# A change to a kernel

A Trainium2 kernel in Tile for eight cores. Each change is traced through the code before it is run; then its result is given, and at the end why.

## The inputs

From the reference program:

~~~python
D_MODEL = 2048
BATCH = 1
SEQ = 256
DEPTH = 1
D_MIX = D_MODEL
A_WIDTH = D_MIX // 2
A_HEADS = 8
A_HEAD_DIM = A_WIDTH // A_HEADS
IDX_HEADS = 16
IDX_DIM = 64
TOPK_MAX = 256
Q_BLOCK = 64
B_WIDTH = D_MIX - A_WIDTH
B_HEADS = 4
B_KEY_WIDTH = B_WIDTH // 2
B_DK = B_KEY_WIDTH // B_HEADS
B_DV = B_WIDTH // B_HEADS
GATE_RANK = 16
GATE_TEMP = 16.0
CHUNK = 64
NUM_BUCKETS = 32
MAX_DISTANCE = 128
EPS = 1e-6
IN_WIDTHS = (A_WIDTH, A_WIDTH, A_WIDTH, A_WIDTH,
             IDX_HEADS * IDX_DIM, IDX_DIM, IDX_HEADS,
             B_KEY_WIDTH, B_KEY_WIDTH, B_WIDTH, B_WIDTH,
             GATE_RANK)
IN_COLS = sum(IN_WIDTHS)
kernel_name = "hymba_dsa_gla_adaln_trunk"
_drawn_inputs = setup_float32
def setup_float32(seed: int = 0) -> dict:
    key = jax.random.key(0)
    ks = jax.random.split(key, 12)
    f32 = jnp.float32
    nrm = lambda k, shape, s: jax.random.normal(k, shape, f32) * s
    return {
        "x": nrm(ks[0], (BATCH, SEQ, D_MODEL), 1.0),
        "c": nrm(ks[1], (BATCH, D_MODEL), 1.0),
        "w_ada": nrm(ks[2], (DEPTH, D_MODEL, 3 * D_MODEL), 0.5 * D_MODEL ** -0.5),
        "b_ada": nrm(ks[3], (DEPTH, 3 * D_MODEL), 0.02),
        "norm_g": 1.0 + nrm(ks[4], (DEPTH, D_MODEL), 0.02),
        "w_in": nrm(ks[5], (DEPTH, D_MODEL, IN_COLS), D_MODEL ** -0.5),
        "w_alpha_up": nrm(ks[6], (DEPTH, GATE_RANK, B_KEY_WIDTH), GATE_RANK ** -0.5),
        "b_alpha": nrm(ks[7], (DEPTH, B_KEY_WIDTH), 0.02),
        "gla_g": 1.0 + nrm(ks[8], (DEPTH, B_DV), 0.02),
        "w_out": nrm(ks[9], (DEPTH, D_MIX, D_MODEL), D_MIX ** -0.5),
        "rel_bias": nrm(ks[10], (NUM_BUCKETS, A_HEADS), 0.5),
        "final_g": 1.0 + nrm(ks[11], (D_MODEL,), 0.02),
    }
def setup_float32(seed=0):
    import zlib
    import numpy as np
    out = dict(_drawn_inputs(seed))
    spreads = {}
    factors = {'b_ada': 3.811,
     'norm_g': 7.565,
     'b_alpha': 30.617,
     'gla_g': 33.376,
     'rel_bias': 3.618,
     'final_g': 8.644}
    for name, (base, spread) in spreads.items():
        noise = np.random.default_rng([zlib.crc32(name.encode()), seed]).standard_normal(out[name].shape)
        drawn = base * np.exp(spread * noise) if base else spread * noise
        out[name] = __import__('jax').numpy.asarray(drawn.astype(out[name].dtype))
    for name, factor in factors.items():
        out[name] = (out[name] * factor).astype(out[name].dtype)
    return out
def setup_inputs():
    return {k: jnp.asarray(v).astype(jnp.bfloat16) for k, v in setup_float32(0).items()}
~~~

## The kernel

This version passes the check below.

~~~python
import math
import numpy as np
from concourse import bass, mybir
from concourse import libnrt as L
BF = mybir.dt.bfloat16
F32 = mybir.dt.float32
SYNC = mybir.DependencyInfo(mybir.DependencyClass.Sync, mybir.DependencyReason.DATA)
ACT = mybir.ActivationFunctionType
OP = mybir.AluOpType
AX = mybir.AxisListType
GROUPS = [list(range(8))]
EIGHT = ("core_a", "core_b", "hbm")
NEG = -(2.0 ** 100)
TAKEN = -(2.0 ** 127)
CLAMP = 16.0 * 80.0
def input_shard_spec():
    return {
        "x": (None, None, EIGHT),
        "norm_g": (None, EIGHT),
        "w_alpha_up": (None, None, ("core_a", "core_b")),
        "b_alpha": (None, ("core_a", "core_b")),
        "gla_g": (None, "hbm"),
        "w_out": (None, None, EIGHT),
        "rel_bias": (None, EIGHT),
        "final_g": (EIGHT,),
    }
def bucket_bounds():
    d = np.arange(256)
    df = np.maximum(d, 1).astype(np.float32)
    large = 16 + (np.log(df / np.float32(16)) / np.float32(math.log(8.0)) * np.float32(16)).astype(np.int32)
    large = np.minimum(large, 31)
    return np.where(d < 16, d, large)
def onehot_table():
    b = bucket_bounds()
    t = np.zeros((33, 384), np.float32)
    for j in range(383):
        d = 255 - j
        if d >= 0:
            t[b[d], j] = 1.0
        else:
            t[32, j] = 1.0
    return t
def selection_table():
    t = np.zeros((128, 32), np.float32)
    for p in range(128):
        t[p, p % 32] = 1.0
    return t
def head_table():
    t = np.zeros((16, 16), np.float32)
    for c in range(4):
        for e in range(2):
            for g in range(2):
                t[4 * (2 * g + c // 2) + 2 * (c % 2) + e, 4 * c + 2 * g + e] = 1.0
    return t
def causal_table():
    t = np.where(np.arange(256)[None, :] <= np.arange(256)[:, None], 0.0, NEG).astype(np.float32)
    return t.reshape(2, 8, 16, 256).transpose(1, 0, 2, 3).reshape(256, 256).astype(mybir.dt.np(BF))
def decay_table():
    tri = np.zeros((128, 128), np.float32)
    for c in (0, 64):
        tri[c:c + 64, c:c + 64] = -np.triu(np.ones((64, 64)))
    mid, last = tri[:, [31, 95]], tri[:, [63, 127]]
    return np.concatenate([tri - np.repeat(mid, 64, axis=1), last - mid, last, mid], axis=1)
def packed_table():
    t = np.zeros((8, 128, 184), np.float32)
    t[:, :, 0:32] = selection_table()
    t[:, :, 32:166] = decay_table()
    t[:, 0:16, 166:182] = head_table()
    t[0::2, :, 182] = 128.0 ** -0.5
    t[1::2, :, 182] = 1.0
    for r in range(8):
        t[r, 2 * (r // 2):2 * (r // 2) + 2, 183] = 1.0 / 256.0
    return t.reshape(1024, 184)
def peer(arm, r):
    phys = L.logical_to_physical_core_id(arm.logical - arm.logical % 8 + r, arm.node_id_4)
    pa = L.PhysicalAddress.from_phys(phys, node_id=arm.node_id_4)
    return dict(pid=pa.pnc, routing_id=pa.rid, dma_engine_mask=L.get_dma_mask_from_physical(arm.pa.phys, phys))
def arrivals(arm, r):
    phys = L.logical_to_physical_core_id(arm.logical - arm.logical % 8 + r, arm.node_id_4)
    return L.get_dma_mask_from_physical(phys, arm.pa.phys).bit_count()
def kernel(tc, ins, outs):
    nc = tc.nc
    with (
        tc.sbuf_pool(name="sb", bufs=1) as sb,
        tc.tile_pool(name="ps", bufs=8, space=bass.MemoryType.PSUM) as ps,
        tc.tile_pool(name="dr", bufs=1, space=bass.MemoryType.DRAM) as dr,
    ):
        body(tc, nc, ins, outs[0], sb, ps, dr)
def body(tc, nc, ins, out, sb, ps, dr):
    pid = nc.sync.partition_id()
    pid_act = nc.scalar.partition_id()
    pid_ve = nc.vector.partition_id()
    par = pid % 2
    pair = pid // 2
    PE, DVE, ACTE, POOL, SP = (nc.tensor, nc.vector, nc.scalar, nc.gpsimd, nc.sync)
    onehot_d = nc.inline_tensor(onehot_table().astype(mybir.dt.np(BF)), name="onehot_tab")
    pack_d = nc.inline_tensor(packed_table(), name="pack_tab")
    causal_d = nc.inline_tensor(causal_table(), name="causal_tab")
    def bank(name):
        return ps.tile([128, 512], F32, name=name, tag="b")
    def bank16(name):
        return ps.tile([128, 1024], BF, name=name, tag="b")
    def tile(name, shape, dt=F32):
        return sb.tile(shape, dt, name=name)
    modc = tile("modc", [128, 4])
    hown = tile("hown", [128, 2, 256], BF)
    hT = [tile(f"hT{b}", [128, 8, 256], BF) for b in range(2)]
    ssx = tile("ssx", [128, 2])
    ssxall = tile("ssxall", [128, 8, 2])
    zst = tile("zst", [128, 8, 2, 2, 16])
    zq8 = tile("zq8", [128, 8, 64])
    ikst = tile("ikst", [128, 32])
    bast = tile("bast", [32, 32], BF)
    ikall = tile("ikall", [128, 8, 2, 16])
    baall = tile("baall", [32, 8, 2, 16], BF)
    zbst = tile("zbst", [128, 2, 256], BF)
    zrx = tile("zrx", [128, 2, 256], BF)
    wsl = tile("wsl", [128, 2, 96], BF)
    sp = tile("sp", [96, 8, 32])
    spall = tile("spall", [96, 8, 32])
    qk = tile("qk", [128, 2, 256], BF)
    vst = tile("vst", [128, 2, 256], BF)
    vv = tile("vv", [128, 2, 2, 128], BF)
    xst = tile("xst", [128, 2, 256], BF)
    qk = tile("qk", [128, 2, 256], BF)
    gg = tile("gg", [128, 2, 256])
    msk = tile("msk", [32, 256], BF)
    mall = tile("mall", [128, 2, 256], BF)
    ssrow = tile("ssrow", [1, 256], BF)
    ssall = tile("ssall", [8, 256], BF)
    mixb = tile("mixb", [128, 256], BF)
    mixball = tile("mixball", [128, 8, 256], BF)
    mixa = tile("mixa", [128, 2, 128], BF)
    mixaall = [tile(f"mixaall{t}", [128, 8, 128], BF) for t in range(2)]
    zall = [tile(f"zall{t}", [128, 8, 256], BF) for t in range(2)]
    zssall = [tile(f"zssall{t}", [128, 8]) for t in range(2)]
    shared = [t[:] for t in (ssxall, *hT, spall, zq8, ikall, baall, zrx, qk, vv, mall, ssall, mixball, *mixaall, *zall, *zssall)]
    E = mybir.EngineType
    with (
        tc.manual_schedule(engines={E.PE, E.DVE, E.Activation, E.Pool, E.SP}),
        tc.collective(replica_groups=GROUPS, shared_outs=shared, sems=20) as cc,
    ):
        (S_XS, S_H0, S_H1, S_WS, S_Z, S_ZB, S_X, S_V, S_M, S_SS, S_MB, S_MA0, S_MA1, S_O0, S_O1, S_Q0, S_Q1, S_IK, S_BA, LOC) = cc.sems
        sent = {r: 0 for r in range(8)}
        LINC = POOL.remote_dma_broadcast_local_sem_inc
        def bcast(dst, src, sem, **pat):
            for r in range(8):
                sent[r] += LINC
            return cc.remote_dma_broadcast_einops(dst, src, remote_sem=sem, local_sem=LOC, **pat)
        def exchange(sem, bufs, sends, wait=True):
            for arm in tc.SwitchCoreId([E.Pool], n=128):
                me = arm.logical % 8
                n = 0
                for r, dst, src in sends(me):
                    to = peer(arm, r)
                    cc.remote_dma(dst, src, remote_sem=sem, local_sem=LOC, **to)
                    n += to["dma_engine_mask"].bit_count()
                if arm.logical < 8:
                    sent[me] += n
                if wait:
                    arrived(arm, sem, bufs, sends)
        def arrived(arm, sem, bufs, sends):
            me = arm.logical % 8
            total = sum(arrivals(arm, s) for s in range(8) for r, _, _ in sends(s) if r == me)
            if total:
                cc.wait_inc(sem, total, acquire=bufs)
        def await_all(sem, bufs, sends):
            for arm in tc.SwitchCoreId([E.Pool], n=128):
                arrived(arm, sem, bufs, sends)
        flow = []
        def paced(inst, depth=5):
            if len(flow) >= depth:
                tc.add_manual_dep(inst.ins, flow[-depth], SYNC, reason="bounded number of loads in flight")
            flow.append(inst.ins.name)
        x_sb = tile("x_sb", [128, 2, 256], BF)
        crow = tile("crow", [16, 128], BF)
        brow = tile("brow", [1, 3, 256], BF)
        gcol = tile("gcol", [128, 2], BF)
        onehot = tile("onehot", [33, 384], BF)
        relb = tile("relb", [32, 1], BF)
        ACTE.dma_start(out=crow[:], in_=ins["c"][0].rearrange("(k p) -> k p", p=128))
        ACTE.dma_start(out=x_sb[:], in_=ins["x"][0].rearrange("(t p) d -> p t d", p=128))
        ACTE.preload_act_table_set("natural_log_exp_and_others")
        w_ada = ins["w_ada"][0].rearrange("(k p) c -> p k c", p=128)
        w_in = ins["w_in"][0].rearrange("(k p) c -> p k c", p=128)
        w_in_b = ins["w_in"][0].rearrange("(r b p) c -> p b r c", b=2, p=128)
        wss = tile("wss", [128, 16, 2, 256], BF)
        for kk in range(0, 16, 4):
            for j in range(2):
                paced(SP.dma_start(out=wss[:, kk:kk + 4, j, :],
                                   in_=w_ada[:, kk:kk + 4, bass.ds(pid * 256 + 2048 * j, 256)]), 5)
            if kk == 0:
                SP.dma_start(out=brow[:], in_=ins["b_ada"].rearrange("o (j c) -> o j c", j=3)[:, :, bass.ds(pid * 256, 256)])
            if kk == 4:
                SP.dma_start(out=gcol[:], in_=ins["norm_g"][0].rearrange("(k p) -> p k", p=128))
        SP.dma_start(out=wsl[:, :, 0:80], in_=w_in[:, bass.ds(pid * 2, 2), 5120:5200])
        SP.dma_start(out=wsl[:, :, 80:96], in_=w_in[:, bass.ds(pid * 2, 2), 8272:8288])
        ones = tile("ones", [128, 128], BF)
        DVE.memset(ones[:], 1.0)
        ones32 = tile("ones32", [128, 128])
        DVE.memset(ones32[:], 1.0)
        eps = tile("eps", [128, 1])
        DVE.memset(eps[:], 1e-6)
        qbias = tile("qbias", [128, 1])
        DVE.memset(qbias[:], -0.5 * math.log(128.0))
        ident = tile("ident", [128, 128], BF)
        POOL.affine_select(out=ident[:], in_=ones[:], pattern=[[-1, 128]], compare_op=OP.is_equal, fill=0.0,
                           base=0, channel_multiplier=1)
        relw = tile("relw", [33, 128], BF)
        POOL.memset(relw[:], NEG)
        walpha = tile("walpha", [33, 128], BF)
        POOL.memset(walpha[0:32], 0.0)
        ident32 = tile("ident32", [128, 128])
        DVE.tensor_copy(out=ident32[:], in_=ident[:])
        sq = tile("sq", [128, 2, 256], BF)
        for t in range(2):
            ACTE.activation(sq[:, t, :], x_sb[:, t, :], ACT.Square, accum_out=ssx[:, t:t + 1])
        cc.wait_inc(S_XS, bcast(ssxall[:], ssx[:], S_XS, repeat="R p f -> S p R f"), acquire=[ssxall[:]])
        for t in range(2):
            POOL.memset(zall[t][:], 0.0)
        wz, wx, wv, wy, wg, wo = (tile(n, [128, 16, 256], BF) for n in ("wz", "wx", "wv", "wy", "wg", "wo"))
        def load(dst, off, ks=(0, 4, 8, 12)):
            for k in ks:
                paced(SP.dma_start(out=dst[:, k:k + 4, :], in_=w_in_b[:, k // 8, k % 8:k % 8 + 4, bass.ds(off, 256)]))
        wz_off = pair * 256 + par * 1104 + 4096
        load(wz, wz_off, (0, 4, 8))
        csig = tile("csig", [16, 128])
        ACTE.activation(csig[:], crow[:], ACT.Exp, scale=-1.0)
        DVE.tensor_scalar(csig[:], csig[:], 1.0, None, OP.add)
        DVE.reciprocal(csig[:], csig[:])
        cact_r = tile("cact_r", [16, 128], BF)
        DVE.tensor_tensor(cact_r[:], csig[:], crow[:], OP.mult)
        pxt = bank16("pxt")
        for t in range(2):
            for b in range(2):
                PE.transpose(pxt[:, 256 * b + 128 * t:256 * b + 128 * (t + 1)], x_sb[:, t, 128 * b:128 * (b + 1)], ident[:])
        pcg = bank16("pcg")
        PE.transpose(pcg[:, 0:16], cact_r[:], ident[0:16, 0:16])
        cT = tile("cT", [128, 16], BF)
        DVE.tensor_copy(out=cT[:], in_=pcg[:, 0:16])
        pmod = bank("pmod")
        warm = bank("warm")
        def mod_cols(ks):
            for k in ks:
                for j in range(2):
                    for h in range(2):
                        c = 2 * j + h
                        PE.matmul(pmod[:, c:c + 1], lhsT=wss[:, k, j, 128 * h:128 * (h + 1)], rhs=cT[:, k:k + 1],
                                  start=(k == 0 and c == 0), stop=(k == 15 and c == 3))
                if k == 3:
                    for j in range(2):
                        for h in range(2):
                            PE.matmul(pmod[:, 2 * j + h:2 * j + h + 1], lhsT=brow[0:1, j, 128 * h:128 * (h + 1)],
                                      rhs=ones[0:1, 0:1], start=False, stop=False)
        def awake(n):
            for w in range(n):
                PE.matmul(warm[:], lhsT=wss[:, w, 0, 0:128], rhs=wss[:, w].rearrange("p a b -> p (a b)"), start=True, stop=True)
        mod_cols(range(0, 8))
        rsx = tile("rsx", [128, 2])
        rdg = tile("rdg", [128, 2, 128])
        rbc = tile("rbc", [128, 256])
        uT = tile("uT", [128, 2, 256])
        DVE.tensor_reduce(rsx[:], ssxall[:].rearrange("p r t -> p t r"), AX.X, OP.add)
        ACTE.activation(rsx[:], rsx[:], ACT.Ln, scale=1.0 / 2048, bias=eps[:, 0:1])
        ACTE.activation(rsx[:], rsx[:], ACT.Exp, scale=-0.5)
        for t in range(2):
            DVE.tensor_scalar(rdg[:, t, :], ident32[:], rsx[:, t:t + 1], None, OP.mult)
        prb = bank("prb")
        PE.matmul(prb[:, 0:256], lhsT=ones32[:], rhs=rdg[:].rearrange("p a b -> p (a b)"), start=True, stop=True)
        DVE.tensor_copy(out=rbc[:], in_=prb[:, 0:256])
        DVE.tensor_tensor(uT[:], pxt[:, 0:512].rearrange("p (b c) -> p b c", b=2),
                          rbc[:].unsqueeze(1).to_broadcast([128, 2, 256]), OP.mult)
        mod_cols(range(8, 12))
        awake(2)
        mod_cols(range(12, 16))
        DVE.scalar_tensor_tensor(out=modc[:, 0:2], in0=pmod[:, 2:4], scalar=1.0, in1=gcol[:], op0=OP.add, op1=OP.mult)
        DVE.tensor_copy(out=modc[:, 2:4], in_=pmod[:, 0:2])
        gates = {}
        def after(inst, gate):
            tc.add_manual_dep(inst.ins, gates[gate].ins.name, SYNC, reason="leave the queues to the exchange")
        DVE.tensor_scalar(hown[:, 0, :], uT[:, 0, :], modc[:, 0:1], modc[:, 2:3], OP.mult, OP.add)
        gates["h"] = ACTE.activation(hown[:, 1, :], uT[:, 1, :], ACT.Identity, bias=modc[:, 3:4], scale=modc[:, 1:2])
        for b in range(2):
            sem = (S_H0, S_H1)[b]
            cc.wait_inc(sem, bcast(hT[b][:], hown[:, b, :], sem, repeat="R p f -> S p R f"), acquire=[hT[b][:]])
        ACTE.dma_start(out=relb[:], in_=ins["rel_bias"][:, :])
        pack = tile("pack", [128, 184])
        causal = tile("causal", [32, 256], BF)
        glag = tile("glag", [128, 1], BF)
        fgb = tile("fgb", [128, 256], BF)
        ACTE.dma_start(out=onehot[:], in_=onehot_d[:, :])
        ACTE.dma_start(out=pack[:], in_=pack_d[bass.ds(pid_act * 128, 128), :])
        ACTE.dma_start(out=causal[:], in_=causal_d[bass.ds(pid_act * 32, 32), :])
        ACTE.dma_start(out=walpha[32:33, :], in_=ins["b_alpha"][:, :])
        ACTE.dma_start(out=glag[:], in_=ins["gla_g"].rearrange("o p -> p o"))
        ACTE.dma_start(out=walpha[16:32, :], in_=ins["w_alpha_up"][0])
        def by_rank(a):
            return a.rearrange("p (t r q) -> p r t q", t=2, r=8)
        awake(6)
        psm = bank("psm")
        for b in range(2):
            PE.matmul(psm[0:96, 0:256], lhsT=wsl[:, b, :], rhs=hown[:, b, :], start=(b == 0), stop=(b == 1))
        gates["s"] = DVE.tensor_copy(out=sp[:].rearrange("p r (t q) -> p r t q", t=2), in_=by_rank(psm[0:96, 0:256]))
        awake(1)
        cc.wait_inc(S_WS, bcast(spall[:], sp[:].rearrange("p r f -> p (r f)"), S_WS, rearrange="R p (S f) -> S p R f"), acquire=[spall[:]])
        POOL.tensor_copy(out=relw[0:32, :], in_=relb[:].to_broadcast([32, 128]))
        smc = tile("smc", [96, 32])
        DVE.tensor_reduce(smc[:], spall[:].rearrange("p r f -> p f r"), AX.X, OP.add)
        iwq = tile("iwq", [16, 32])
        for e in range(2):
            DVE.tensor_copy(out=ikst[64 * e:64 * (e + 1), :], in_=smc[0:64, :])
        DVE.tensor_copy(out=bast[:], in_=smc[64:96, :])
        DVE.tensor_copy(out=iwq[:], in_=smc[64:80, :])
        cc.wait_inc(S_IK, bcast(ikall[:].rearrange("p r t q -> p r (t q)"), ikst[:], S_IK, repeat="R p f -> S p R f"), acquire=[ikall[:]])
        cc.wait_inc(S_BA, bcast(baall[:].rearrange("p r t q -> p r (t q)"), bast[:], S_BA, repeat="R p f -> S p R f"), acquire=[baall[:]])
        sel, ntri, hsel, xscale = pack[:, 0:32], pack[:, 32:166], pack[0:16, 166:182], pack[:, 182:183]
        brep = tile("brep", [128, 384], BF)
        bd = dr.tile([128, 384], BF, name="bd")
        wv_off = pair * 256 + par * 4176 + 2048
        held = SP.dma_start(out=wz[:, 12:16, :], in_=w_in_b[:, 1, 4:8, bass.ds(wz_off, 256)])
        after(held, "h")
        paced(held)
        held = SP.dma_start(out=wv[:, 0:4, :], in_=w_in_b[:, 0, 0:4, bass.ds(wv_off, 256)])
        after(held, "s")
        paced(held)
        load(wv, wv_off, (4,))
        def hk(k):
            return hT[k // 8][:, k % 8, :]
        def columns(ps_of, w, js, ks):
            for k in ks:
                for j in js:
                    p, first, last = ps_of(j)
                    PE.matmul(p, lhsT=w[:, k, 128 * j:128 * (j + 1)], rhs=hk(k),
                              start=(k == 0 and first), stop=(k == 15 and last))
        pz = [bank("pz0"), bank("pz1")]
        z_of = lambda j: (pz[j][:, 0:256], True, True)
        columns(z_of, wz, (0, 1), range(0, 12))
        pb = bank("pb")
        PE.matmul(pb[:, 0:384], lhsT=relw[:], rhs=onehot[:], start=True, stop=True)
        columns(z_of, wz, (0, 1), range(12, 16))
        ACTE.copy(out=zst[:, :, 0], in_=by_rank(pz[0][:, 0:256]))
        gates["z"] = DVE.tensor_copy(out=zst[:, :, 1], in_=by_rank(pz[1][:, 0:256]))
        ACTE.copy(out=zbst[:, 0], in_=pz[0][:, 0:256])
        DVE.tensor_copy(out=zbst[:, 1], in_=pz[1][:, 0:256])
        ACTE.copy(out=brep[:], in_=pb[:, 0:384])
        baT = tile("baT", [33, 2, 8, 16], BF)
        POOL.memset(baT[32:33], 1.0)
        ACTE.copy(out=baT[0:32], in_=baall[:].rearrange("p r t q -> p t r q"))
        def zb_sends(me):
            p, i = me // 2, me % 2
            return [(2 * (2 * (p % 2) + j) + e, zrx[:, p // 2], zbst[:, j])
                    for j in range(2) for e in range(2)] if i == 1 else []
        cc.wait_inc(S_Z, bcast(zq8[:], zst[:].rearrange("p r j t q -> p (r j t q)"), S_Z, rearrange="R p (S f) -> S p R f"),
                    acquire=[zq8[:]])
        exchange(S_ZB, [zrx[:]], zb_sends)
        held = SP.dma_start(out=wv[:, 8:12, :], in_=w_in_b[:, 1, 0:4, bass.ds(wv_off, 256)])
        after(held, "z")
        paced(held)
        load(wv, wv_off, (12,))
        load(wx, pair * 256 + par * 1024)
        pv = bank("pv")
        def v_proj(ks):
            for k in ks:
                for t in range(2):
                    PE.matmul(pv[:, 256 * t:256 * (t + 1)], lhsT=hk(k)[:, 128 * t:128 * (t + 1)], rhs=wv[:, k, :],
                              start=(k == 0 and t == 0), stop=(k == 15 and t == 1))
        v_proj(range(0, 5))
        piw = bank("piw")
        for c in range(4):
            PE.matmul(piw[32 * c:32 * (c + 1), 0:4], lhsT=iwq[:], rhs=hsel[:, 4 * c:4 * (c + 1)],
                      start=True, stop=True)
        v_proj(range(5, 8))
        ppre = bank("ppre")
        for t in range(2):
            s = slice(128 * t, 128 * (t + 1))
            PE.matmul(ppre[:, s], lhsT=baT[:, t].rearrange("p r q -> p (r q)"), rhs=walpha[:], start=(t == 0), stop=(t == 1))
        meanw = tile("meanw", [8, 128], BF)
        zq = tile("zq", [128, 4, 64])
        DVE.tensor_copy(out=zq[:], in_=zq8[:].rearrange("p (a b) f -> p a b f", b=2)[:, :, 0, :])
        iwp = tile("iwp", [128, 4])
        DVE.tensor_copy(out=iwp[:], in_=piw[:, 0:4])
        selw = tile("selw", [128, 32])
        POOL.tensor_copy(out=meanw[:], in_=pack[0:8, 183:184].to_broadcast([8, 128]))
        DVE.tensor_scalar(selw[:], sel, iwp[:, 3:4], None, OP.mult)
        rl = tile("rl", [128, 4, 256])
        psc = [bank(f"psc{i}") for i in range(4)]
        for g in range(2):
            for e in range(2):
                PE.matmul(psc[2 * g + e][:, 0:256], lhsT=zq[64 * e:64 * (e + 1), 2 * g:2 * g + 2, :].rearrange("p a b -> p (a b)"),
                          rhs=ikall[64 * e:64 * (e + 1)].rearrange("p r t q -> p t r q"), start=True, stop=True)
        acc = tile("acc", [128, 256])
        DVE.tensor_scalar(acc[:], psc[0][:, 0:256], 0.0, iwp[:, 0:1], OP.max, OP.mult)
        for i in (1, 2, 3):
            ACTE.activation(rl[:, i, :], psc[i][:, 0:256], ACT.Relu)
            if i < 3:
                DVE.scalar_tensor_tensor(out=acc[:], in0=rl[:, i, :], scalar=iwp[:, i:i + 1], in1=acc[:], op0=OP.mult, op1=OP.add)
        v_proj(range(8, 10))
        psel = bank("psel")
        PE.matmul(psel[0:32, 0:256], lhsT=ident[0:32, 0:32], rhs=causal[:], start=True, stop=False)
        PE.matmul(psel[0:32, 0:256], lhsT=selw[:], rhs=rl[:, 3, :], start=False, stop=False)
        PE.matmul(psel[0:32, 0:256], lhsT=sel, rhs=acc[:], start=False, stop=True)
        v_proj(range(10, 13))
        la = tile("la", [128, 256])
        lr = tile("lr", [128, 256])
        lm = tile("lm", [128, 256])
        ACTE.activation(la[:], ppre[:, 0:256], ACT.Abs)
        ACTE.activation(la[:], la[:], ACT.Exp, scale=-1.0)
        ACTE.activation(lr[:], ppre[:, 0:256], ACT.Relu, scale=-1.0)
        ACTE.activation(la[:], la[:], ACT.Ln, bias=1.0)
        POOL.tensor_tensor(lm[:], la[:], lr[:], OP.add)
        pbc = bank("pbc")
        for t in range(2):
            PE.matmul(pbc[:, 134 * t:134 * (t + 1)], lhsT=lm[:, 128 * t:128 * (t + 1)], rhs=ntri, start=True, stop=True)
        v_proj(range(13, 16))
        for j, off in ((1, 7248), (0, 3072)):
            for k in range(0, 16, 4):
                if j == 0 and k == 0:
                    SP.dma_start(out=bd[:], in_=brep[:])
                paced(SP.dma_start(out=wy[:, k:k + 4, 128 * j:128 * (j + 1)],
                                   in_=w_in_b[:, k // 8, k % 8:k % 8 + 4, bass.ds(pid * 128 + off, 128)]))
        tb = tile("tb", [128, 256], BF)
        skew = bd[:].rearrange("p j -> (p j)")[127:127 + 383 * 128].rearrange("(p j) -> p j", j=383)
        SP.dma_start(out=tb[:], in_=skew[:, 0:256])
        SP.dma_start(out=fgb[:], in_=ins["final_g"].rearrange("(o p) -> o p", o=1).to_broadcast([128, 256]))
        def load_wg(ks):
            for k in ks:
                yield SP.dma_start(out=wg[:, k:k + 4, :], in_=w_ada[:, k:k + 4, bass.ds(pid * 256 + 4096, 256)])
        for inst in load_wg((0, 4)):
            paced(inst, 4)
        bc = tile("bc", [128, 2, 134])
        dd = tile("dd", [128, 2, 128])
        ACTE.copy(out=bc[:], in_=pbc[:, 0:268].rearrange("p (a b) -> p a b", a=2))
        work = tile("work", [32, 256])
        top = tile("top", [32, 8, 8])
        for i in range(8):
            src = work[:] if i else psel[0:32, 0:256]
            DVE.max(out=top[:, i, :], in_=src)
            DVE.match_replace(out=work[:], in_to_replace=top[:, i, :], in_values=src, imm_value=TAKEN)
            if i == 1:
                DVE.tensor_scalar(dd[:], bc[:, :, 0:128], CLAMP, -CLAMP, OP.min, OP.max)
        DVE.tensor_scalar(msk[:], work[:], TAKEN, NEG, OP.not_equal, OP.mult)
        wlm = tile("wlm", [128, 3, 2, 2])
        def v_sends(me):
            p, i = me // 2, me % 2
            return [(2 * p + j, vv[:, i, t, :], vst[:, t, 128 * j:128 * (j + 1)]) for j in range(2) for t in range(2)]
        ACTE.activation(wlm[:].rearrange("p w t c -> p t w c"), bc[:, :, 128:134].rearrange("p t (w c) -> p t w c", w=3), ACT.Exp, scale=1.0 / 16)
        wl = wlm[:].rearrange("p w t c -> p w (t c)")
        ddf = dd[:].rearrange("p a b -> p (a b)")
        eq = tile("eq", [128, 256])
        ek = tile("ek", [128, 256])
        qt = tile("qt", [128, 256], BF)
        kd = tile("kd", [128, 384], BF)
        qd = tile("qd", [128, 256], BF)
        kt = tile("kt", [128, 256], BF)
        ACTE.activation(ek[:], ddf, ACT.Exp, scale=-1.0 / 16)
        ACTE.activation(eq[:], ddf, ACT.Exp, scale=1.0 / 16, bias=qbias[:, 0:1])
        POOL.tensor_tensor(kt[:], ek[:], zrx[:, 1], OP.mult)
        POOL.tensor_tensor(qt[:], eq[:], zrx[:, 0], OP.mult)
        ACTE.copy(out=vst[:], in_=pv[:].rearrange("p (j t) -> p j t", j=2))
        wk = tile("wk", [128, 2, 2])
        ACTE.activation(wk[:, 0, 0:1], wlm[:, 0, 0, 0:1], ACT.Copy, scale=wlm[:, 1, 0, 1:2])
        ACTE.copy(out=wk[:, 0, 1:2], in_=wlm[:, 0, 0, 1:2])
        ACTE.activation(wk[:, 1, :], wk[:, 0, :], ACT.Copy, scale=wlm[:, 1, 1, 0:1])
        exchange(S_V, [vv[:]], v_sends, wait=False)
        kd_w = ((0, wk[:, 0, 0:1]), (1, wk[:, 0, 1:2]), (0, wk[:, 1, 0:1]), (1, wk[:, 1, 1:2]), (0, wl[:, 0, 0:1]), (2, wl[:, 0, 2:3]))
        for n, (j, w) in enumerate(kd_w):
            if n < 4:
                ACTE.activation(kd[:, 64 * n:64 * (n + 1)], kt[:, 64 * j:64 * (j + 1)], ACT.Copy, scale=w)
            else:
                POOL.tensor_scalar(kd[:, 64 * n:64 * (n + 1)], kt[:, 64 * j:64 * (j + 1)], w, None, OP.mult)
        for j in range(1, 4):
            c = slice(64 * j, 64 * (j + 1))
            ACTE.activation(qd[:, c], qt[:, c], ACT.Copy, scale=wl[:, 2, j:j + 1])
        px = [bank("px0"), bank("px1")]
        x_of = lambda j: (px[j][:, 0:256], True, True)
        await_all(S_V, [vv[:]], v_sends)
        columns(x_of, wx, (0, 1), range(0, 10))
        pkt = bank16("pkt")
        for n in range(2):
            PE.transpose(pkt[:, 128 * n:128 * (n + 1)], kd[:, 128 * n:128 * (n + 1)], ident[:])
            PE.transpose(pkt[0:64, 256 + 128 * n:384 + 128 * n], kd[:, 256 + 64 * n:320 + 64 * n], ident[:])
        pat = bank("pat")
        for t in range(2):
            s = slice(128 * t, 128 * (t + 1))
            PE.matmul(pat[:, s], lhsT=kt[:, s], rhs=qt[:, s], start=True, stop=True)
        ktT = tile("ktT", [128, 4, 128], BF)
        atf = tile("atf", [128, 2, 128], BF)
        ACTE.copy(out=ktT[:, 0:2], in_=pkt[:, 0:256].rearrange("p (a b) -> p a b", a=2))
        ACTE.copy(out=ktT[0:64, 2:4], in_=pkt[0:64, 256:512].rearrange("p (a b) -> p a b", a=2))
        ACTE.copy(out=atf[:], in_=pat[:, 0:256].rearrange("p (a b) -> p a b", a=2))
        atm = tile("atm", [128, 2, 128], BF)
        for t in range(2):
            POOL.affine_select(out=atm[:, t, :], in_=atf[:, t, :], pattern=[[1, 128]], compare_op=OP.is_ge, fill=0.0,
                               base=0, channel_multiplier=-1)
        POOL.memset(atm[0:64, :, 64:128], 0.0)
        columns(x_of, wx, (0, 1), range(10, 16))
        ACTE.activation(xst[:, 0, :], px[0][:, 0:256], ACT.Copy, scale=xscale)
        gates["x"] = DVE.tensor_scalar(xst[:, 1, :], px[1][:, 0:256], xscale, None, OP.mult)
        for n, inst in enumerate(load_wg((8, 12))):
            if n == 0:
                after(inst, "x")
            paced(inst, 3)
        def x_sends(me):
            p, i = me // 2, me % 2
            return [(2 * p + j, qk[:, i, :], xst[:, j, :]) for j in range(2)]
        inc = sum(bcast(mall[:, t, :], msk[16 * t:16 * (t + 1), :], S_M, repeat="R q s -> S (R q) s") for t in range(2))
        exchange(S_X, [qk[:]], x_sends, wait=False)
        gcf = tile("gcf", [128, 1])
        stm = tile("stm", [128, 3, 128], BF)
        pu = bank("pu")
        PE.matmul(pu[:, 0:128], lhsT=ktT[0:64, 2, :], rhs=vv[0:64, 1, 0, :], start=True, stop=False)
        PE.matmul(pu[:, 128:256], lhsT=ktT[:, 0, :], rhs=vv[:, 1, 0, :], start=False, stop=False)
        PE.matmul(pu[:, 256:384], lhsT=ktT[:, 1, :], rhs=vv[:, 1, 0, :], start=False, stop=False)
        PE.matmul(pu[:, 256:384], lhsT=ktT[0:64, 3, :], rhs=vv[0:64, 1, 1, :], start=False, stop=True)
        ACTE.copy(out=stm[:], in_=pu[:, 0:384].rearrange("p (a b) -> p a b", a=3))
        ACTE.copy(out=gcf[:], in_=glag[:])
        py1 = bank("py1")
        y_of = lambda j: (py1[:, 0:256], True, True)
        columns(y_of, wy, (1,), range(0, 4))
        sge = tile("sge", [128, 2, 256])
        def silu(p, j, c):
            ACTE.activation(sge[:, j, c], p, ACT.Exp, scale=-1.0)
            ACTE.activation(sge[:, j, c], sge[:, j, c], ACT.Ln, bias=1.0)
            ACTE.activation(sge[:, j, c], sge[:, j, c], ACT.Exp, scale=-1.0)
        po = bank("po")
        for t in range(2):
            s = slice(128 * t, 128 * (t + 1))
            PE.matmul(po[:, s], lhsT=vv[:, 1, t, :], rhs=atm[:, t, :], start=(t == 0), stop=False)
        for j in (1, 2, 3):
            s = slice(64 * j, 64 * (j + 1))
            PE.matmul(po[:, s], lhsT=stm[:, j - 1, :], rhs=qd[:, s], start=False, stop=(j == 3))
        osq = tile("osq", [128, 256], BF)
        og = tile("og", [128, 256])
        ACTE.activation(osq[:], po[:, 0:256], ACT.Square)
        columns(y_of, wy, (1,), range(4, 8))
        pss = bank("pss")
        PE.matmul(pss[0:1, 0:256], lhsT=ones[:, 0:1], rhs=osq[:], start=True, stop=True)
        gates["ss"] = ACTE.copy(out=ssrow[:], in_=pss[0:1, 0:256])
        inc_ss = bcast(ssall[:], ssrow[:], S_SS, repeat="R p f -> S (R p) f")
        await_all(S_X, [qk[:]], x_sends)
        cc.wait_inc(S_M, inc, acquire=[mall[:]])
        cc.wait_inc(S_SS, inc_ss, acquire=[ssall[:]])
        columns(y_of, wy, (1,), range(8, 16))
        tbm = tile("tbm", [128, 2, 256], BF)
        DVE.tensor_tensor(tbm[:, 0, 0:128], mall[:, 0, 0:128], tb[:, 128:256], OP.add)
        DVE.tensor_tensor(tbm[:, 1, :], mall[:, 1, :], tb[:], OP.add)
        ACTE.activation(sge[:, 1], py1[:, 0:256], ACT.Exp, scale=-1.0)
        ACTE.activation(sge[:, 1], sge[:, 1], ACT.Ln, bias=1.0)
        py0 = [bank("py00"), bank("py01")]
        def y0(t, ks):
            for k in ks:
                PE.matmul(py0[t][:, 0:128], lhsT=wy[:, k, 0:128], rhs=hk(k)[:, 128 * t:128 * (t + 1)],
                          start=(k == 0), stop=(k == 15))
        ACTE.activation(sge[:, 1], sge[:, 1], ACT.Exp, scale=-1.0)
        nmx = tile("nmx", [128, 2])
        sm = tile("sm", [128, 2])
        pr = tile("pr", [128, 384], BF)
        dg = tile("dg", [128, 2, 128], BF)
        pT = tile("pT", [128, 384], BF)
        lsl = [slice(0, 128), slice(128, 384)]
        plg = [bank("plg0"), bank("plg1")]
        def logits(t):
            n = 128 * (t + 1)
            PE.matmul(plg[t][:, 0:n], lhsT=ident[:], rhs=tbm[:, t, 0:n], start=True, stop=False)
            PE.matmul(plg[t][:, 0:n], lhsT=qk[:, 0, 128 * t:128 * (t + 1)], rhs=qk[:, 1, 0:n], start=False, stop=True)
        def weights(t):
            n = 128 * (t + 1)
            DVE.tensor_reduce(nmx[:, t:t + 1], plg[t][:, 0:n], AX.X, OP.max, negate=True)
            ACTE.activation(pr[:, lsl[t]], plg[t][:, 0:n], ACT.Exp, bias=nmx[:, t:t + 1], accum_out=sm[:, t:t + 1])
        def inverse(t):
            DVE.reciprocal(sm[:, t:t + 1], sm[:, t:t + 1])
            DVE.tensor_scalar(dg[:, t, :], ident[:], sm[:, t:t + 1], None, OP.mult)
        pgt = bank("pgt")
        def gate_columns(ks):
            for k in ks:
                for h in range(2):
                    PE.matmul(pgt[:, h:h + 1], lhsT=wg[:, k, 128 * h:128 * (h + 1)], rhs=cT[:, k:k + 1],
                              start=(k == 0 and h == 0), stop=False)
        y0(0, range(0, 8))
        logits(0)
        logits(1)
        pms = bank("pms")
        PE.matmul(pms[:, 0:256], lhsT=meanw[:], rhs=ssall[:], start=True, stop=True)
        rr = tile("rr", [128, 256])
        weights(0)
        ACTE.activation(rr[:], pms[:, 0:256], ACT.Ln, bias=eps[:, 0:1])
        ACTE.activation(rr[:], rr[:], ACT.Exp, scale=-0.5)
        weights(1)
        DVE.tensor_tensor(gg[:, 1, :], py1[:, 0:256], sge[:, 1, :], OP.mult)
        DVE.scalar_tensor_tensor(out=og[:], in0=po[:, 0:256], scalar=gcf[:, 0:1], in1=gg[:, 1, :], op0=OP.mult, op1=OP.mult)
        DVE.tensor_tensor(mixb[:], og[:], rr[:], OP.mult)
        cc.wait_inc(S_MB, bcast(mixball[:], mixb[:], S_MB, repeat="R p f -> S p R f"), acquire=[mixball[:]])
        inverse(0)
        wo_v = ins["w_out"][0].rearrange("(k p) c -> p k c", p=128)
        for k in (8, 12, 0, 4):
            inst = SP.dma_start(out=wo[:, k:k + 4, :], in_=wo_v[:, k:k + 4, :])
            if k == 8:
                after(inst, "ss")
            paced(inst, 4)
        ppt = [bank("ppt0"), bank("ppt1")]
        poa = [bank("poa0"), bank("poa1")]
        def turn(t, copy):
            n = 128 * (t + 1)
            for b in range(t + 1):
                PE.matmul(ppt[t][:, 128 * b:128 * (b + 1)], lhsT=pr[:, 128 * (t + b):128 * (t + b + 1)], rhs=dg[:, t, :],
                          start=(b == 0), stop=(b == t))
            copy(out=pT[:, lsl[t]], in_=ppt[t][:, 0:n])
        def apply(t):
            for b in range(t + 1):
                PE.matmul(poa[t][:, 0:128], lhsT=vv[:, 0, b, :], rhs=pT[:, 128 * (t + b):128 * (t + b + 1)],
                          start=(b == 0), stop=(b == t))
        def mix(t):
            c = slice(128 * t, 128 * (t + 1))
            DVE.tensor_tensor(gg[:, 0, c], py0[t][:, 0:128], sge[:, 0, c], OP.mult)
            DVE.tensor_tensor(mixa[:, t, :], poa[t][:, 0:128], gg[:, 0, c], OP.mult)
            sem = (S_MA0, S_MA1)[t]
            cc.wait_inc(sem, bcast(mixaall[t][:], mixa[:, t, :], sem, repeat="R p f -> S p R f"), acquire=[mixaall[t][:]])
        y0(0, range(8, 16))
        c0 = slice(0, 128)
        c1 = slice(128, 256)
        gate_columns(range(0, 16))
        for h in range(2):
            PE.matmul(pgt[:, h:h + 1], lhsT=brow[0:1, 2, 128 * h:128 * (h + 1)], rhs=ones[0:1, 0:1],
                      start=False, stop=(h == 1))
        gtc = tile("gtc", [128, 2])
        gdg = tile("gdg", [128, 2, 128], BF)
        ACTE.copy(out=gtc[:], in_=pgt[:, 0:2])
        silu(py0[0][:, 0:128], 0, c0)
        turn(0, DVE.tensor_copy)
        inverse(1)
        for h in range(2):
            DVE.tensor_scalar(gdg[:, h, :], ident[:], gtc[:, h:h + 1], None, OP.mult)
        y0(1, range(0, 6))
        pg = bank("pg")
        gbc = tile("gbc", [128, 256], BF)
        wog = tile("wog", [128, 16, 256], BF)
        def gated(k):
            DVE.tensor_tensor(wog[:, k:k + 4, :], wo[:, k:k + 4, :], gbc[:].unsqueeze(1).to_broadcast([128, 4, 256]), OP.mult)
        apply(0)
        turn(1, ACTE.copy)
        PE.matmul(pg[:, 0:256], lhsT=ones[:], rhs=gdg[:].rearrange("p a b -> p (a b)"), start=True, stop=True)
        ACTE.copy(out=gbc[:], in_=pg[:, 0:256])
        y0(1, range(6, 16))
        mix(0)
        gated(8)
        apply(1)
        silu(py0[1][:, 0:128], 0, c1)
        gated(12)
        mix(1)
        for k in (0, 4):
            gated(k)
        pyo = [bank("pyo0"), bank("pyo1")]
        awake(2)
        def wo_x(t):
            PE.matmul(pyo[t][:, 0:256], lhsT=ident[:], rhs=x_sb[:, t, :], start=True, stop=False)
        def wo_a(t, last=False):
            for r in range(8):
                PE.matmul(pyo[t][:, 0:256], lhsT=mixaall[t][:, r, :], rhs=wog[:, r, :], start=False, stop=(last and r == 7))
        def wo_b(t, last=False):
            for r in range(8):
                PE.matmul(pyo[t][:, 0:256], lhsT=mixball[:, r, 128 * t:128 * (t + 1)], rhs=wog[:, 8 + r, :],
                          start=False, stop=(last and r == 7))
        zss = tile("zss", [128, 2])
        zsq = tile("zsq", [128, 256], BF)
        fs = tile("fs", [128, 2])
        res = tile("res", [128, 2, 2048], BF)
        out_v = out[0].rearrange("(t p) d -> p t d", p=128)
        def o_sends(t):
            return lambda me: [(0, zall[t][:, me], zall[t][:, 0])] if me else []
        def gather(t):
            DVE.tensor_tensor(zall[t][:, 0, :], pyo[t][:, 0:256], fgb[:], OP.mult)
            exchange((S_O0, S_O1)[t], [zall[t][:]], o_sends(t), wait=False)
            ACTE.activation(zsq[:], pyo[t][:, 0:256], ACT.Square, accum_out=zss[:, t:t + 1])
            sem = (S_Q0, S_Q1)[t]
            cc.wait_inc(sem, bcast(zssall[t][:].unsqueeze(2), zss[:, t:t + 1], sem, repeat="R p f -> S p R f"), acquire=[zssall[t][:]])
        def scale_of(t):
            DVE.tensor_reduce(fs[:, t:t + 1], zssall[t][:], AX.X, OP.add)
            ACTE.activation(fs[:, t:t + 1], fs[:, t:t + 1], ACT.Ln, scale=1.0 / 2048, bias=eps[:, 0:1])
            ACTE.activation(fs[:, t:t + 1], fs[:, t:t + 1], ACT.Exp, scale=-0.5)
        def result(t):
            r_v = res[:, t, :].rearrange("p (r c) -> p r c", r=8)
            DVE.tensor_scalar(r_v[:, 0:6], zall[t][:, 0:6], fs[:, t:t + 1], None, OP.mult)
            ACTE.activation(r_v[:, 6:8], zall[t][:, 6:8], ACT.Copy, scale=fs[:, t:t + 1])
            SP.dma_start(out=out_v[:, t, :], in_=res[:, t, :])
        wo_x(0)
        wo_x(1)
        wo_b(0)
        wo_a(0, True)
        wo_b(1)
        wo_a(1, True)
        gather(0)
        await_all(S_O0, [zall[0][:]], o_sends(0))
        scale_of(0)
        gather(1)
        result(0)
        await_all(S_O1, [zall[1][:]], o_sends(1))
        scale_of(1)
        result(1)
        for arm in tc.SwitchCoreId([E.Pool], n=128):
            cc.wait_inc(LOC, sent[arm.logical % 8], block_collective=True)
~~~

## The check

Each version is built for the chip and then run in the instruction-level simulator with its race detector on. The run must end, and the outputs must be finite and agree with the reference within bounds. A version can fail by a data race, a semaphore race, a deadlock, NaN or inf, wrong values, a read of memory that it has not written, or a refusal by the build. The simulator fills memory that was never written with NaN and refuses most reads of bytes that still belong to an earlier tile. Tile gives a tile its slot at its first write; tiles of one tag take their slots in the order in which the code first writes them, while other ready work may be reordered; a deadlock over slots is found when the kernel is built. The race detector takes semaphore waits and drains, with what follows from them, as order. Queue order serves between TensorE's matmuls and transposes, except in the row-tile case below; on another engine it does not order a compute instruction's write after an earlier compute instruction's read, whatever the distance. It also counts as data races, when nothing orders them, two engines on one PSUM bank and 32-partition quadrant, reads included; two matmuls from different row tiles of one tiling mode into one bank and quadrant; and two Pool instructions in which different Q7 cores both read or both write the same 16 partitions, the cores being counted from each operand's start partition. A wait on an engine's compute instruction covers its earlier compute instructions. Most reads of SBUF or PSUM bytes last written under another tensor's name are refused, padding included.

## Change 1, to the kernel above

~~~diff
--- before.py
+++ after.py
@@ -544,14 +544,11 @@
         tbm = tile("tbm", [128, 2, 256], BF)
         DVE.tensor_tensor(tbm[:, 0, 0:128], mall[:, 0, 0:128], tb[:, 128:256], OP.add)
         DVE.tensor_tensor(tbm[:, 1, :], mall[:, 1, :], tb[:], OP.add)
-        ACTE.activation(sge[:, 1], py1[:, 0:256], ACT.Exp, scale=-1.0)
-        ACTE.activation(sge[:, 1], sge[:, 1], ACT.Ln, bias=1.0)
         py0 = [bank("py00"), bank("py01")]
         def y0(t, ks):
             for k in ks:
                 PE.matmul(py0[t][:, 0:128], lhsT=wy[:, k, 0:128], rhs=hk(k)[:, 128 * t:128 * (t + 1)],
                           start=(k == 0), stop=(k == 15))
-        ACTE.activation(sge[:, 1], sge[:, 1], ACT.Exp, scale=-1.0)
         nmx = tile("nmx", [128, 2])
         sm = tile("sm", [128, 2])
         pr = tile("pr", [128, 384], BF)
@@ -576,27 +573,6 @@
                 for h in range(2):
                     PE.matmul(pgt[:, h:h + 1], lhsT=wg[:, k, 128 * h:128 * (h + 1)], rhs=cT[:, k:k + 1],
                               start=(k == 0 and h == 0), stop=False)
-        y0(0, range(0, 8))
-        logits(0)
-        logits(1)
-        pms = bank("pms")
-        PE.matmul(pms[:, 0:256], lhsT=meanw[:], rhs=ssall[:], start=True, stop=True)
-        rr = tile("rr", [128, 256])
-        weights(0)
-        ACTE.activation(rr[:], pms[:, 0:256], ACT.Ln, bias=eps[:, 0:1])
-        ACTE.activation(rr[:], rr[:], ACT.Exp, scale=-0.5)
-        weights(1)
-        DVE.tensor_tensor(gg[:, 1, :], py1[:, 0:256], sge[:, 1, :], OP.mult)
-        DVE.scalar_tensor_tensor(out=og[:], in0=po[:, 0:256], scalar=gcf[:, 0:1], in1=gg[:, 1, :], op0=OP.mult, op1=OP.mult)
-        DVE.tensor_tensor(mixb[:], og[:], rr[:], OP.mult)
-        cc.wait_inc(S_MB, bcast(mixball[:], mixb[:], S_MB, repeat="R p f -> S p R f"), acquire=[mixball[:]])
-        inverse(0)
-        wo_v = ins["w_out"][0].rearrange("(k p) c -> p k c", p=128)
-        for k in (8, 12, 0, 4):
-            inst = SP.dma_start(out=wo[:, k:k + 4, :], in_=wo_v[:, k:k + 4, :])
-            if k == 8:
-                after(inst, "ss")
-            paced(inst, 4)
         ppt = [bank("ppt0"), bank("ppt1")]
         poa = [bank("poa0"), bank("poa1")]
         def turn(t, copy):
@@ -615,39 +591,65 @@
             DVE.tensor_tensor(mixa[:, t, :], poa[t][:, 0:128], gg[:, 0, c], OP.mult)
             sem = (S_MA0, S_MA1)[t]
             cc.wait_inc(sem, bcast(mixaall[t][:], mixa[:, t, :], sem, repeat="R p f -> S p R f"), acquire=[mixaall[t][:]])
-        y0(0, range(8, 16))
+        def gated(k):
+            DVE.tensor_tensor(wog[:, k:k + 4, :], wo[:, k:k + 4, :], gbc[:].unsqueeze(1).to_broadcast([128, 4, 256]), OP.mult)
         c0 = slice(0, 128)
         c1 = slice(128, 256)
+        rr = tile("rr", [128, 256])
+        gtc = tile("gtc", [128, 2])
+        gdg = tile("gdg", [128, 2, 128], BF)
+        gbc = tile("gbc", [128, 256], BF)
+        wog = tile("wog", [128, 16, 256], BF)
+        logits(0)
+        logits(1)
+        ACTE.activation(sge[:, 1], py1[:, 0:256], ACT.Exp, scale=-1.0)
+        weights(0)
+        ACTE.activation(sge[:, 1], sge[:, 1], ACT.Ln, bias=1.0)
+        weights(1)
+        ACTE.activation(sge[:, 1], sge[:, 1], ACT.Exp, scale=-1.0)
+        inverse(0)
+        y0(0, range(0, 16))
+        turn(0, DVE.tensor_copy)
+        DVE.tensor_tensor(gg[:, 1, :], py1[:, 0:256], sge[:, 1, :], OP.mult)
+        pms = bank("pms")
+        PE.matmul(pms[:, 0:256], lhsT=meanw[:], rhs=ssall[:], start=True, stop=True)
+        ACTE.activation(rr[:], pms[:, 0:256], ACT.Ln, bias=eps[:, 0:1])
+        DVE.scalar_tensor_tensor(out=og[:], in0=po[:, 0:256], scalar=gcf[:, 0:1], in1=gg[:, 1, :], op0=OP.mult, op1=OP.mult)
+        ACTE.activation(rr[:], rr[:], ACT.Exp, scale=-0.5)
+        inverse(1)
+        gates["mb"] = DVE.tensor_tensor(mixb[:], og[:], rr[:], OP.mult)
+        cc.wait_inc(S_MB, bcast(mixball[:], mixb[:], S_MB, repeat="R p f -> S p R f"), acquire=[mixball[:]])
         gate_columns(range(0, 16))
         for h in range(2):
             PE.matmul(pgt[:, h:h + 1], lhsT=brow[0:1, 2, 128 * h:128 * (h + 1)], rhs=ones[0:1, 0:1],
                       start=False, stop=(h == 1))
-        gtc = tile("gtc", [128, 2])
-        gdg = tile("gdg", [128, 2, 128], BF)
+        apply(0)
+        silu(py0[0][:, 0:128], 0, c0)
         ACTE.copy(out=gtc[:], in_=pgt[:, 0:2])
-        silu(py0[0][:, 0:128], 0, c0)
-        turn(0, DVE.tensor_copy)
-        inverse(1)
+        mix(0)
         for h in range(2):
             DVE.tensor_scalar(gdg[:, h, :], ident[:], gtc[:, h:h + 1], None, OP.mult)
-        y0(1, range(0, 6))
+        y0(1, range(0, 4))
+        turn(1, ACTE.copy)
+        y0(1, range(4, 16))
         pg = bank("pg")
-        gbc = tile("gbc", [128, 256], BF)
-        wog = tile("wog", [128, 16, 256], BF)
-        def gated(k):
-            DVE.tensor_tensor(wog[:, k:k + 4, :], wo[:, k:k + 4, :], gbc[:].unsqueeze(1).to_broadcast([128, 4, 256]), OP.mult)
-        apply(0)
-        turn(1, ACTE.copy)
         PE.matmul(pg[:, 0:256], lhsT=ones[:], rhs=gdg[:].rearrange("p a b -> p (a b)"), start=True, stop=True)
+        apply(1)
+        ACTE.activation(sge[:, 0, c1], py0[1][:, 0:128], ACT.Exp, scale=-1.0)
         ACTE.copy(out=gbc[:], in_=pg[:, 0:256])
-        y0(1, range(6, 16))
-        mix(0)
+        ACTE.activation(sge[:, 0, c1], sge[:, 0, c1], ACT.Ln, bias=1.0)
+        ACTE.activation(sge[:, 0, c1], sge[:, 0, c1], ACT.Exp, scale=-1.0)
         gated(8)
-        apply(1)
-        silu(py0[1][:, 0:128], 0, c1)
-        gated(12)
         mix(1)
-        for k in (0, 4):
+        wo_v = ins["w_out"][0].rearrange("(k p) c -> p k c", p=128)
+        for k in (8, 12, 0, 4):
+            inst = SP.dma_start(out=wo[:, k:k + 4, :], in_=wo_v[:, k:k + 4, :])
+            if k == 8:
+                after(inst, "ss")
+            if k == 4:
+                after(inst, "mb")
+            paced(inst, 4)
+        for k in (12, 0, 4):
             gated(k)
         pyo = [bank("pyo0"), bank("pyo1")]
         awake(2)
~~~

### Trace

1. The diff, in order.
- Hunk 1 removes the three `sge[:, 1]` activations that stood around `py0`.
- Hunk 2 removes the block from `y0(0, range(0, 8))` to the `wo` loads: logits, weights, `pms`, `rr`, `mixb`, the S_MB broadcast, `inverse(0)`, and four `SP.dma_start(out=wo[...])`.
- Hunk 3 moves `gated` and the tiles `gtc`, `gdg`, `gbc`, `wog` upward and re-adds the block in another order. `y0(0)` becomes one run of 16. `turn(0)` goes before `pms`, and `mix(0)` before `y0(1)`. `silu` for t=1 is written out. The `wo` loads return after `gated(8)` and `mix(1)`, with a new gate `"mb"`. The later loop is `for k in (12, 0, 4): gated(k)`.
- PSUM tag `b` gets a new first-write order. No shape changes, and no semaphore is added.

2. PSUM slots, eight for tag `b`. Question: can the new first-write order starve? At the start of the changed region `warm` (used again by `awake(2)`), `py1` and `po` are live; `pss` is released by the copy to `ssrow`. That makes 3. `plg0` and `plg1` make 5. `weights(0)` and `weights(1)` read them, both need `tbm` and `qk`, and both precede `y0` in the code. `py00` is 6 and `ppt0` 7 even if both `plg` banks were still held, and `pms` is the eighth. `pgt` then needs one release. The `plg` banks are freed by `weights`, and `ppt0` by `DVE.tensor_copy` in `turn(0)`. None of those waits on `pgt`.

3. The rest of the ring. After `mixb`, `py1`, `po` and `pms` are free as well. Then `pgt`, `poa0`, `py01`, `ppt1`, `pg` and `poa1` are written. `pgt` is freed by the copy into `gtc`, while `py00` and `poa0` are freed by `mix(0)`. At most `warm`, `py00`, `pgt`, `poa0`, `py01`, `ppt1`, `pg` would be live before `poa1`, which still fits in 8. `pyo0` and `pyo1` follow `mix(1)`'s reads. No cycle appears.

4. The softmax chain. `logits(t)` starts with the identity matmul, `start=True`, then adds `qk`. `weights(0)` writes `nmx[:, 0:1]`, `pr[:, 0:128]` and `sm[:, 0:1]`. `inverse(0)` writes `dg[:, 0, :]`, and `turn(0)` reads `pr[:, 0:128]` and `dg[:, 0]`, all written earlier in the code. `inverse(1)` precedes `turn(1)`, whose loop b=0,1 reads `pr[:, 128:256]` and `pr[:, 256:384]`. `apply(0)` follows `turn(0)` and `apply(1)` follows `turn(1)`. Order here is by data.

5. The gate and `rr` chain. The three `sge[:, 1]` activations are in order Exp, Ln, Exp, and `gg[:, 1, :]` reads the last. `pms` reads `meanw` and `ssall`; S_SS was waited on before the changed region. `rr` is Ln then Exp before `mixb`. `po` is read by `og` from PSUM alone, with `gcf` and `gg` in SBUF, so only one PSUM tensor input is taken, as the Trainium skill's PSUM page demands. `mixb` is broadcast with the same S_MB wait and buffer. This closes.

6. `silu` for t=0. `silu(py0[0][:, 0:128], 0, c0)` comes after `y0(0, range(0, 16))`, whose last matmul is k=15. `mix(0)` reads `sge[:, 0, c0]`, `py0[0]` and `poa[0]`; all three are written earlier. For t=1, `y0(1, range(0, 4))` has `start` at k=0 and `y0(1, range(4, 16))` has `stop` at k=15, sixteen terms in total. The written-out Exp, Ln, Exp on `sge[:, 0, c1]` all precede `mix(1)`. No fault here.

7. Broadcast accounting. The Pool waits in code order are S_MB, S_MA0, S_MA1, the same order on every core as before. `sent` grows by `LINC` per call and the number of calls is unchanged. No increment is lost.

8. The gates. `gates["mb"]` is assigned at the `mixb` instruction, before `after(inst, "mb")` for k=4. `paced(inst, 4)` uses earlier entries of `flow`. The loads of `wo` at k=8, 12, 0, 4 depend on earlier loads, on `ss`, and the last on `mb`; none of these needs a `wo` load. No cycle.

9. `wo` itself. Question: who writes `wo[:, 8:12, :]` before `gated(8)` reads it? `wo` is created by the tuple `wz, wx, wv, wy, wg, wo`. The `load` calls fill only `wz`, `wv` and `wx`; `wy` and `wg` have their own loads, and `wo` has none there. The only writers are the four `SP.dma_start(out=wo[:, k:k + 4, :], ...)`.

10. Their position in the new code. The tail reads `ACTE.activation(sge[:, 0, c1], ..., ACT.Exp, scale=-1.0)`, then `gated(8)`, then `mix(1)`, and only then `wo_v = ...` and the loop over k = 8, 12, 0, 4. In the old code the loads stood well ahead of the first `gated`. Now `gated(8)` runs `DVE.tensor_tensor(wog[:, 8:12, :], wo[:, 8:12, :], ...)` with no earlier write of `wo`.

11. Could the load be moved ahead of the read by dependency tracking? Dependencies follow program order: a read written before a write makes the write wait for the read. The load at k=8 is thus ordered after `gated(8)` and does not feed it. The first write of `wo`, which gives it its slot, is that later load. `gated(8)` has no data on any schedule.

12. Could a later statement repair the content of `wog[:, 8:12, :]`? The final loop is `for k in (12, 0, 4)`, which follows the loads and covers 12–15, 0–3 and 4–7. It leaves 8 out. `wo_b` with r=0..3 reads `wog[:, 8 + r, :]`, so the unfilled product would also reach `pyo` on both t.

13. Weighing. PSUM slots, softmax, gates, semaphores and accumulation flags close. The certain fault is the read of `wo[:, 8:12, :]` ahead of its only write, on every core. NaN in `pyo` would be a consequence, but the read of never-written memory comes first. The forecast is a failure by that read, at the build or when the simulator meets `gated(8)`.

Verdict before the run: it reads memory that it has not written, or goes out of bounds (chance of passing: 2 in 100).

### Result

The version read memory that it had not written, or went out of bounds.

~~~text
concourse.bass_interp.WorkerFailure: Worker process crashed during simulation: 2 (exit code 1), 5 (exit code 1), 6 (exit code 1), 8 (exit code 1)
Worker 2 raised RuntimeError: Attempt to read data for sbuf tensor wo_199 (id: 62) accessed memory that's uninitialized
(The other workers' errors are in this exception's `raised`, and on stderr.)
~~~

## Trying a fix

Step 10, with steps 11 and 12, names the fault: `wo_199` in worker 2's message is `wo`, read by `gated(8)` before its loads. The repair writes all four slices beforehand. Directly behind the S_MB broadcast, `gates["mb"]` exists and no `gated` call has come.

~~~diff
--- before.py
+++ after.py
@@ -620,4 +620,12 @@
         gates["mb"] = DVE.tensor_tensor(mixb[:], og[:], rr[:], OP.mult)
         cc.wait_inc(S_MB, bcast(mixball[:], mixb[:], S_MB, repeat="R p f -> S p R f"), acquire=[mixball[:]])
+        wo_v = ins["w_out"][0].rearrange("(k p) c -> p k c", p=128)
+        for k in (8, 12, 0, 4):
+            inst = SP.dma_start(out=wo[:, k:k + 4, :], in_=wo_v[:, k:k + 4, :])
+            if k == 8:
+                after(inst, "ss")
+            if k == 4:
+                after(inst, "mb")
+            paced(inst, 4)
         gate_columns(range(0, 16))
         for h in range(2):
@@ -642,12 +650,4 @@
         gated(8)
         mix(1)
-        wo_v = ins["w_out"][0].rearrange("(k p) c -> p k c", p=128)
-        for k in (8, 12, 0, 4):
-            inst = SP.dma_start(out=wo[:, k:k + 4, :], in_=wo_v[:, k:k + 4, :])
-            if k == 8:
-                after(inst, "ss")
-            if k == 4:
-                after(inst, "mb")
-            paced(inst, 4)
         for k in (12, 0, 4):
             gated(k)
~~~

Every `gated` call now follows the load of its slice, so each read waits for data. The gates `ss` and `mb` are both assigned earlier, and neither waits for `wo`, so no cycle forms. The loads keep their order and pacing; no tile, bank or semaphore count is added. What remains is a second fault hidden by the first, in the reordered PSUM first writes or the softmax tail, where a recount finds a free bank at every step. Chance of passing: 90 in 100.

The patched version passed the check.

The run confirms that `wo` is filled before each `gated` call reads it, and no second fault showed; the patched version was not run on a chip. The patch cures the fault, and the only order it adds is that `gated(8)` waits for the load at k=8. It gives up the place of the loads after `mix(1)` and keeps the rest of the change, gate `mb` included. Moving `gated(8)` below the loads would also put the read after its write (not run).

## Why change 1 failed

The rule that decides the case is that Tile derives dependencies from the order in which the code traces accesses; it comes from the code's order and the check's refusal of unwritten memory. Before the change the four loads stood above the first `gated` call.

A chip would be harmed too: `wog[:, 8:12, :]` would hold products of whatever bytes lay there, so the output would be wrong (not run on a chip).

The trace in hindsight. The forecast was right. Steps 9 to 11 decided it, and step 12 rightly finds that block 8 is never redone. The read was refused in the simulator, one of the two places that step 13 left open.

Step 7 is false in calling S_MB, S_MA0 and S_MA1 "Pool waits": by default `cc.wait_inc` only declares a count and holds no engine, and this core's later accesses of the acquired buffer wait for it. Its conclusion that no increment is lost stands.

The message names the tensor and not the instruction, but `gated` is the only reader of `wo`, and only `gated(8)` stands above the loads.

To carry over. When a block of loads is moved down past compute in a Tile kernel, check for each consumer of the loaded tile, one by one, that its load still stands earlier in the code; a split loop such as `gated(8)` apart from `gated(12)` can leave one consumer above the loads.
